# HGRN intra-block scan levels: repacking the two widest levels in PSUM, and the matching TensorE pacing and VectorE evacuation

A Trainium2 kernel in raw Bass, reviewed for correctness before it was run.

## The reference

~~~python
import math
import jax, jax.numpy as jnp
from jax import lax
import numpy as np
D_MODEL = 1024
BATCH = 1
SEQ = 2048
DEPTH = 1
D_MIX = D_MODEL
HG_HEADS = 4
HG_DK = 128
HG_DV = 128
HG_WIDTH = HG_HEADS * HG_DV
HG_CHUNK = 64
AT_HEADS = 8
AT_HEAD_DIM = 64
AT_WIDTH = AT_HEADS * AT_HEAD_DIM
DILATED_PATTERNS = ((128, 1), (512, 4), (2048, 16))
ATT_BLOCK = 128
ROPE_THETA = 10000.0
NORM_EPS = 1e-6
IN_SPLITS = (HG_HEADS * HG_DK, HG_HEADS * HG_DK, HG_WIDTH, HG_WIDTH,
             AT_WIDTH, AT_WIDTH, AT_WIDTH, AT_WIDTH)
IN_COLS = sum(IN_SPLITS)
kernel_name = "hgrn2_dilated_attn_parallel_hybrid"
def rms_norm(x, w):
    xf = x.astype(jnp.float32)
    y = xf * lax.rsqrt(jnp.mean(xf * xf, axis=-1, keepdims=True) + NORM_EPS)
    return y * w.astype(jnp.float32)
def rope(x, positions):
    half = x.shape[-1] // 2
    inv_freq = 1.0 / (ROPE_THETA ** (jnp.arange(half, dtype=jnp.float32) / half))
    ang = positions.astype(jnp.float32)[:, None] * inv_freq[None, :]
    cos = jnp.cos(ang)[:, None, :]
    sin = jnp.sin(ang)[:, None, :]
    x1, x2 = x[..., :half], x[..., half:]
    return jnp.concatenate([x1 * cos - x2 * sin, x2 * cos + x1 * sin], axis=-1)
def hgrn2_mixer(q, f_logit, i, lb):
    B, S, H, DK = q.shape
    DV = i.shape[-1]
    C = HG_CHUNK
    nC = S // C
    log_f = jnp.logaddexp(jnp.log(lb), jnp.log1p(-lb) + jax.nn.log_sigmoid(f_logit))
    k = -jnp.expm1(log_f)
    q = jax.nn.silu(q)
    def chunks(t):
        return t.reshape(B, nC, C, H, t.shape[-1]).transpose(1, 0, 3, 2, 4)
    causal = (jnp.arange(C)[:, None] >= jnp.arange(C)[None, :])[:, :, None]
    def step(state, inp):
        qc, kc, vc, gc = inp
        b = jnp.cumsum(gc, axis=2)
        o_inter = jnp.einsum('bhck,bhkv->bhcv', qc * jnp.exp(b), state)
        diff = b[:, :, :, None, :] - b[:, :, None, :, :]
        decay = jnp.exp(jnp.where(causal, diff, -jnp.inf))
        scores = jnp.einsum('bhtk,bhtsk,bhsk->bhts', qc, decay, kc)
        o_intra = jnp.einsum('bhts,bhsv->bhtv', scores, vc)
        b_last = b[:, :, -1:, :]
        k_dec = kc * jnp.exp(b_last - b)
        new_state = jnp.exp(b_last[:, :, 0, :])[..., None] * state + \
            jnp.einsum('bhsk,bhsv->bhkv', k_dec, vc)
        return new_state, o_inter + o_intra
    state0 = jnp.zeros((B, H, DK, DV), jnp.float32)
    _, out = lax.scan(step, state0, (chunks(q), chunks(k), chunks(i), chunks(log_f)))
    return out.transpose(1, 0, 3, 2, 4).reshape(B, S, H, DV)
def dilated_window_attention(q, k, v, window, dilation):
    B, S, H, Dh = q.shape
    span = window // dilation
    assert span <= ATT_BLOCK
    BLK = ATT_BLOCK
    L = S // dilation
    nb = -(-L // BLK)
    Lp = nb * BLK
    def to_sub(t):
        t = t.reshape(B, L, dilation, H, Dh).transpose(0, 2, 3, 1, 4)
        return jnp.pad(t, ((0, 0), (0, 0), (0, 0), (0, Lp - L), (0, 0)))
    def band(t):
        tp = jnp.pad(t, ((0, 0), (0, 0), (0, 0), (BLK, 0), (0, 0)))
        tp = tp.reshape(B, dilation, H, nb + 1, BLK, Dh)
        return jnp.concatenate([tp[:, :, :, :-1], tp[:, :, :, 1:]], axis=-2)
    qb = to_sub(q).reshape(B, dilation, H, nb, BLK, Dh)
    kb = band(to_sub(k))
    vb = band(to_sub(v))
    s = jnp.einsum('bdhnqc,bdhnkc->bdhnqk', qb, kb) * (Dh ** -0.5)
    qi = jnp.arange(BLK)[:, None]
    kj = jnp.arange(2 * BLK)[None, :]
    dist = qi + BLK - kj
    key_idx = jnp.arange(nb)[:, None, None] * BLK + kj[None] - BLK
    valid = (dist >= 0)[None] & (dist <= span)[None] & (key_idx >= 0)
    s = jnp.where(valid, s, -jnp.inf)
    m = jnp.max(s, axis=-1, keepdims=True)
    p = jnp.exp(s - m)
    l = jnp.sum(p, axis=-1, keepdims=True)
    o = jnp.einsum('bdhnqk,bdhnkc->bdhnqc', p, vb) / l
    lse = (m + jnp.log(l))[..., 0]
    o = o.reshape(B, dilation, H, Lp, Dh)[:, :, :, :L].transpose(0, 3, 1, 2, 4).reshape(B, S, H, Dh)
    lse = lse.reshape(B, dilation, H, Lp)[..., :L].transpose(0, 3, 1, 2).reshape(B, S, H)
    return o, lse
def setup_inputs(seed: int = 0) -> dict:
    key = jax.random.key(seed)
    ks = jax.random.split(key, 8)
    x = jax.random.normal(ks[0], (BATCH, SEQ, D_MODEL), jnp.float32)
    norm_w = 1.0 + 0.02 * jax.random.normal(ks[1], (DEPTH, D_MODEL), jnp.float32)
    w_in = jax.random.normal(ks[2], (DEPTH, D_MODEL, IN_COLS), jnp.float32) * D_MODEL ** -0.5
    hgrn_lb_logits = 0.5 * jax.random.normal(ks[3], (DEPTH + 1, HG_HEADS * HG_DK), jnp.float32)
    hg_norm_w = 1.0 + 0.02 * jax.random.normal(ks[4], (DEPTH, HG_HEADS * HG_DV), jnp.float32)
    w_out = jax.random.normal(ks[5], (DEPTH, D_MIX, D_MODEL), jnp.float32) * D_MIX ** -0.5
    final_norm_w = 1.0 + 0.02 * jax.random.normal(ks[6], (D_MODEL,), jnp.float32)
    return {"x": x, "norm_w": norm_w, "w_in": w_in, "hgrn_lb_logits": hgrn_lb_logits,
            "hg_norm_w": hg_norm_w, "w_out": w_out, "final_norm_w": final_norm_w}
def reference(x, norm_w, w_in, hgrn_lb_logits, hg_norm_w, w_out, final_norm_w):
    B, S, _ = x.shape
    positions = jnp.arange(S, dtype=jnp.int32)
    lb_table = jnp.cumsum(jax.nn.softmax(hgrn_lb_logits.astype(jnp.float32), axis=0), axis=0)
    split_points = list(np.cumsum(IN_SPLITS)[:-1])
    h = x
    for layer in range(DEPTH):
        u = rms_norm(h, norm_w[layer])
        proj = jnp.einsum('bsd,dc->bsc', u, w_in[layer].astype(jnp.float32))
        hg_q, hg_f, hg_i, hg_z, at_q, at_k, at_v, at_z = jnp.split(proj, split_points, axis=-1)
        lb = jnp.clip(lb_table[layer], 1e-6, 1.0 - 1e-6).reshape(HG_HEADS, HG_DK)
        o_hg = hgrn2_mixer(hg_q.reshape(B, S, HG_HEADS, HG_DK),
                           hg_f.reshape(B, S, HG_HEADS, HG_DK),
                           hg_i.reshape(B, S, HG_HEADS, HG_DV), lb)
        g = hg_norm_w[layer].astype(jnp.float32).reshape(HG_HEADS, HG_DV)
        o_hg = o_hg * lax.rsqrt(jnp.mean(o_hg * o_hg, axis=-1, keepdims=True) + NORM_EPS) * g
        o_hg = o_hg.reshape(B, S, HG_WIDTH) * jax.nn.silu(hg_z)
        q = rope(at_q.reshape(B, S, AT_HEADS, AT_HEAD_DIM), positions)
        k = rope(at_k.reshape(B, S, AT_HEADS, AT_HEAD_DIM), positions)
        v = at_v.reshape(B, S, AT_HEADS, AT_HEAD_DIM)
        outs, lses = [], []
        for window, dilation in DILATED_PATTERNS:
            o_i, lse_i = dilated_window_attention(q, k, v, window, dilation)
            outs.append(o_i)
            lses.append(lse_i)
        mix_w = jax.nn.softmax(jnp.stack(lses, axis=0), axis=0)[..., None]
        o_at = jnp.sum(mix_w * jnp.stack(outs, axis=0), axis=0)
        o_at = o_at.reshape(B, S, AT_WIDTH) * jax.nn.silu(at_z)
        mixed = jnp.concatenate([o_hg, o_at], axis=-1)
        y = jnp.einsum('bsc,cd->bsd', mixed, w_out[layer].astype(jnp.float32))
        h = h + y.astype(h.dtype)
    return rms_norm(h, final_norm_w).astype(x.dtype)
_drawn_inputs = setup_inputs
def setup_inputs(seed=0):
    import zlib
    import numpy as np
    out = dict(_drawn_inputs(seed))
    spreads = {}
    factors = {'norm_w': 4.613, 'hgrn_lb_logits': 2.71, 'hg_norm_w': 7.514, 'final_norm_w': 2.738}
    for name, (base, spread) in spreads.items():
        noise = np.random.default_rng([zlib.crc32(name.encode()), seed]).standard_normal(out[name].shape)
        drawn = base * np.exp(spread * noise) if base else spread * noise
        out[name] = __import__('jax').numpy.asarray(drawn.astype(out[name].dtype))
    for name, factor in factors.items():
        out[name] = (out[name] * factor).astype(out[name].dtype)
    return out
~~~

## The kernel before

This version passed the check below.

Parts that the change does not touch are left out, as marked.

~~~python
import itertools
from contextlib import ExitStack
import numpy as np
import concourse.bass as bass
from concourse import mybir
F32 = mybir.dt.float32
F32R = mybir.dt.float32r
I32 = mybir.dt.int32
ALU = mybir.AluOpType
ACT = mybir.ActivationFunctionType
P = 128
SEQ, D = 2048, 1024
KT_N = D // P
TILES = SEQ // P
HG_UNITS, AT_UNITS = 4, 4
DENSE = HG_UNITS
AT_BLOCKS = AT_UNITS * 4
AT_TILES = AT_UNITS * 16
HG_PIECES = 4 * (2 * HG_UNITS + 3)
GC = 256
PIECES = 4
X_SLOTS = 4
Q_SLOTS = 3
NEAR_SLOTS = 3
FAR_SLOTS = 6
AT_SLOTS = 3
MX_SLOTS = 4
BLOCKS = 4
BT = SEQ // BLOCKS
CH = BT // P
HD = 64
EPS = 1e-6
PARTS = 8
LEVELS = 5
MASKED = -1e30
ONE = 1
HG_BLOCKS = HG_UNITS * BLOCKS
HG_TILES = ((3, 3, 3, 3), (4, 4, 4, 4), (4, 4, 4, 4), (2, 3, 6, 5))
SPLIT_AT = (1, 4, 7, 10)
def hg_steps():
    steps = [("N", 0, 0), ("G", 0, 0), ("G", 0, 1), ("P", 0, 0)] + [("V", 0, i) for i in range(2)]
    steps += [("G", 0, 2), ("G", 0, 3), ("K", 0, 0), ("L", 0, 0), ("P", 0, 1)]
    steps += [("V", 0, 2), ("V", 0, 3)] + [("T", 0, t) for t in range(4)]
    for n in range(HG_BLOCKS):
        u, b = divmod(n, BLOCKS)
        tile = sum(HG_TILES[u][:b]) + (4 if u == 0 else 0)
        tiles = [("T", u, tile + i) for i in range(HG_TILES[u][b])]
        steps.append(("M", u, b))
        if n + 1 < HG_BLOCKS:
            steps += [("K", *divmod(n + 1, BLOCKS)), ("L", *divmod(n + 1, BLOCKS))]
        if b == 0 and u > 0:
            steps += [("V", u, 2), ("V", u, 3)]
        if n + 2 < HG_BLOCKS:
            steps.append(("P", *divmod(n + 2, BLOCKS)))
        else:
            steps += tiles[:2]
# ... lines 57 to 70 left out
HG_STEPS = hg_steps()
# ... lines 72 to 89 left out
def far_runs(tile):
    runs, kk, many = [], 0, tile // CH % BLOCKS + 1
    while kk < many:
        run = min(many - kk, FAR_SLOTS - far_slot(tile, kk) % FAR_SLOTS)
        runs.append((kk, run))
        kk += run
    return runs
def far_loads(tile):
    return sum(len(far_runs(z)) for z in range(tile % 2, tile + 1, 2))
def build(nc, x, w_groups, w_units, w_out, norm_w, gate_g, lb_logits, final_w, rope, near_mask, far_mask, tri_masks, out):
    vg_dram = nc.dram_tensor("values_gates", (HG_UNITS, SEQ, GC), F32, kind="Internal").ap()
    v_dram = nc.dram_tensor("values", (2, SEQ, GC), F32, kind="Internal").ap()
    mixed_dram = nc.dram_tensor("mixed", (SEQ, D // 2), F32, kind="Internal").ap()
    at_dram = nc.dram_tensor("attended", (D // 2, SEQ), F32, kind="Internal").ap()
    wt_dram = nc.dram_tensor("mix_weights", (AT_BLOCKS, 2, 2, BT), F32, kind="Internal").ap()
    stat_dram = nc.dram_tensor("far_stats", (AT_BLOCKS, BT * 4), F32, kind="Internal").ap()
    with ExitStack() as ctx:
        BASE = 1152
        def at(name, start, shape, dt=F32):
            return nc.alloc_sbuf_tensor_at(name, [P] + list(shape), dt, offset=BASE + 4 * start)
        def sem(name):
            return ctx.enter_context(nc.semaphore(name))
        bank = [ctx.enter_context(nc.psum_tensor(f"bank{i}", [P, 512], F32)) for i in range(8)]
        U_HI, U_LO, W_AT, STAGE, IDENT, SG, VG, ROOM_AT, NW = 0, 16384, 32768, 40960, 41984, 42112, 42368, 42880, 57040
        ROOM = NW - ROOM_AT
# ... lines 115 to 149 left out
        q_in = r.take(BT)
        st = r.take(CH, P)
        k_tok = r.take(CH, P)
        states = [r.take(CH, P) for _ in range(2)]
# ... lines 154 to 196 left out
        w16, _ = take("w16", [2, 2, CH])
        u_raw = at("u_raw", U_LO, [KT_N, SEQ])
        wo_hi = [u_hi[:, :, 512 * s:512 * s + 512] for s in range(2)]
        wo_lo = [u_lo[:, :, 512 * s:512 * s + 512] for s in range(2)]
        wo_raw = [u_raw[:, :, 512 * s:512 * s + 512] for s in range(2)]
        strips = iter([U + SEQ * k + D + 512 * z for U in (U_HI, U_LO) for k in range(KT_N) for z in range(2)])
        def late(name, shape, dt=F32):
            where = [next(strips) for _ in range(int(np.prod(shape)) // 512)]
            assert where[-1] - where[0] < D
            return at(name, where[0], shape, dt)
        mT_hi = [late(f"mT_hi{s}", [KT_N, P], F32R) for s in range(2)]
        mT_lo = [late(f"mT_lo{s}", [KT_N, P], F32R) for s in range(2)]
        xr = [late(f"xr{s}", [D]) for s in range(MX_SLOTS)]
        hh = [late(f"hh{s}", [D]) for s in range(2)]
        hsq, fw = late("hsq", [D]), late("fw", [D])
        at_in = [late(f"at_in{s}", [4, P]) for s in range(AT_SLOTS)]
        mx = [late(f"mx{s}", [D // 2]) for s in range(MX_SLOTS)]
        last_gate = late("last_gate", [BT])
        ms_f, rs_f, o_half = at("ms_f", STAGE, [TILES]), at("rs_f", STAGE + TILES, [TILES]), at("o_half", STAGE + 2 * TILES, [1])
        def gate_of(n):
            return last_gate[:, :] if n == AT_BLOCKS - 1 else gate[:, :]
        def y_bank(t, half):
            return ((bank[0], bank[7]) if t == 0 or t % 2 else (bank[3], bank[6]))[half]
        def turn_bank(t):
            return (bank[0], bank[7])[t] if t < 2 else bank[1 + t % 2]
        const_ready, tri_landed, lb_landed = sem("const_ready"), sem("tri_landed"), sem("lb_landed")
        lb_step, lb_ready, g_landed = sem("lb_step"), sem("lb_ready"), sem("g_landed")
        x_landed0, x_landed1, xsq_done = sem("x_landed0"), sem("x_landed1"), sem("xsq_done")
        rstd_done, xn_done, xT_done = sem("rstd_done"), sem("xn_done"), sem("xT_done")
        un_done, uhi_done, ulo_done = sem("un_done"), sem("uhi_done"), sem("ulo_done")
        w_landed0, w_landed1, hi_done = sem("w_landed0"), sem("w_landed1"), sem("hi_done")
        lo_done, vz_ready, sig_done = sem("lo_done"), sem("vz_ready"), sem("sig_done")
        gate_done, gated, vg_stored0 = sem("gate_done"), sem("gated"), sem("vg_stored0")
        vg_stored1, q_ready, f_ready = sem("vg_stored1"), sem("q_ready"), sem("f_ready")
        sq_done, f_read, q_read = sem("sq_done"), sem("f_read"), sem("q_read")
        fk_ready, lev_ready, lev_mm = sem("fk_ready"), sem("lev_ready"), sem("lev_mm")
        lev_read, kt_mm, kt_read = sem("lev_read"), sem("kt_mm"), sem("kt_read")
        u_mm, st_ready, o_mm = sem("u_mm"), sem("st_ready"), sem("o_mm")
        osq_done, rs_done, out_done0 = sem("osq_done"), sem("rs_done"), sem("out_done0")
        out_done1, vg_loaded0, vg_loaded1 = sem("out_done1"), sem("vg_loaded0"), sem("vg_loaded1")
        out_stored0, out_stored1, cur_ready = sem("out_stored0"), sem("out_stored1"), sem("cur_ready")
        passed_sp, passed_dve, passed_pool = sem("passed_sp"), sem("passed_dve"), sem("passed_pool")
        lb_cur = sem("lb_cur")
# ... lines 240 to 272 left out
        AHEAD = 12
        def fillers(tile, first, many):
            at_ = AHEAD + 6 * tile + first
            return fill[at_:at_ + many]
        def dst_of(piece):
            if piece < HG_PIECES:
# ... lines 279 to 281 left out
            if piece < HG_PIECES + 2:
                kind, half = 2, piece - HG_PIECES
            else:
                kind, half = divmod((piece - HG_PIECES - 2) % 6, 2)
            st_ = stage[piece % 2][:, :, :].rearrange("p a b -> p (a b)").rearrange("p (k c) -> p k c", k=4)
            rows = slice(4 * half, 4 * half + 4)
            if kind == 2:
                return z_hi[:, rows, :], z_lo[:, rows, :], st_
            cols = slice(P * kind, P * kind + P)
            return w_hi[1][:, rows, cols], w_lo[1][:, rows, cols], st_
        def gather_keys(queue, n, heads=(0, 1)):
            cols = slice((n % BLOCKS) * BT, (n % BLOCKS + 1) * BT)
            for h in heads:
                for z in range(2):
                    queue.dma_start(ks[h][64 * z:64 * z + 64, cols].bitcast(F32),
                                    turned[z][64 + 32 * h:96 + 32 * h, :, :].bitcast(F32)).then_inc(ks_landed[h], 16)
        def first_raw(i):
            return stage[i][:, :, :] if i < 2 else w_raw[:, 2 * (i - 2):2 * (i - 2) + 2, :]
        def vz_bank(t, beside):
            if beside == "queries":
                return bank[0]
            return {"prologue": (bank[7], bank[0]), "hgrn": (bank[7], bank[5]), "dense": (bank[1], bank[2])}[beside][t % 2]
        def value_bank(u, t):
            return "queries" if u == HG_UNITS - 1 and t >= 5 and t % 2 else "hgrn"
        def unit_pieces(v):
            first = HG_PIECES + 2 + 6 * (v - 1)
            return range(first, first + 6)
        ctx.enter_context(nc.allow_non_contiguous_dma(reason="strips of 512 bytes and more"))
        block = ctx.enter_context(nc.Block())
        @block.sync
        def _(sp):
# ... lines 313 to 398 left out
            def load_near(T):
                v, t = divmod(T, TILES)
                src = v_dram[v // 2, t * P:(t + 1) * P, (v % 2) * P:(v % 2 + 1) * P]
                sp.dma_start(near_v[:, T % NEAR_SLOTS, :], src.rearrange("(m c) n -> c m n", c=CH))\
                    .then_inc(nv_landed[T % NEAR_SLOTS], 16)
            def load_far(T):
                v, t = divmod(T, TILES)
                for kk, many in far_runs(T):
                    z = far_slot(T, kk) % FAR_SLOTS
                    src = v_dram[v // 2, kk * BT:(kk + many) * BT, (v % 2) * P:(v % 2 + 1) * P]
                    sp.dma_start(far_v[:, z:z + many, :], src.rearrange("(k m c) n -> c m k n", c=CH, m=P)[T % CH])\
                        .then_inc(fv_landed[T % 2], 16)
            def gather_queries(n, h):
                for z in range(2):
                    src = turned[z][32 * h:32 * h + 32, :, :].bitcast(F32).rearrange("p a b -> p (a b)")
                    sp.dma_start(qd[(2 * n + h) % Q_SLOTS][64 * z:64 * z + 64, :, :].bitcast(F32).rearrange("p a b -> p (a b)"),
                                 src[:, None, :].to_broadcast([32, 2, 2 * BT])).then_inc(qd_landed[h], 16)
            load_piece(2 * DENSE + 2, 2)
            load_piece(2 * DENSE + 2, 3)
# ... lines 418 to 424 left out
            for t in range(TILES):
                phase1_store(DENSE + 1, t, True)
                if t == 5:
                    after(qk_lo, 1)
# ... lines 429 to 448 left out
            def widen_weights(n):
                after(wt_stored, 16 * (n + 1))
                after(b_read, min(n + 3, AT_BLOCKS))
                for h in range(2):
                    sp.dma_start(wide[HD * h:HD * h + HD, :, :], wt_dram[n, :, h, :][None, :, :].to_broadcast([HD, 2, BT]))\
# ... lines 454 to 541 left out
        def _(pe):
            def split_matmuls(dst, lhs_hi, lhs_lo, rhs_hi, rhs_lo, done, pieces=None):
                for k in range(KT_N):
# ... lines 545 to 551 left out
                    yield last
            def run(matmuls):
                for _ in matmuls:
                    pass
            def phase1_tile(U, t, beside):
                if t >= 2:
                    pe.wait_ge(sig_done, U * 16 + (t - 1))
                if beside == "queries":
                    pe.wait_ge(q_read, HG_BLOCKS + ONE)
                if beside == "hgrn" and t % 2:
                    pe.wait_ge(st_ready, steps_before("M", ("T", U - 1, t)) + ONE)
                sl = slice(t * P, (t + 1) * P)
                yield from split_matmuls(vz_bank(t, beside)[:, 0:GC],
                                         lambda k: u_hi[:, k, sl], lambda k: u_lo[:, k, sl],
                                         lambda k: w_hi[0][:, k, :], lambda k: w_lo[0][:, k, :], vz_ready,
                                         U * 8 if t == 0 else None)
            pe.wait_ge(const_ready, 16 + 1)
            pe.sem_inc(lev_mm, LEVELS)
            def x_transposes(t):
                pe.wait_ge(xn_done, t + 1)
                if t >= 2:
                    pe.wait_ge(un_done, t - 1)
                for k in range(KT_N):
                    last = nc.tensor.transpose(bank[1 + 2 * (t % 2) + k // 4][:, (k % 4) * P:(k % 4 + 1) * P],
                                               xn[t % 2][:, k * P:(k + 1) * P], ident[:, :])
                last.then_inc(xT_done, 1)
            def idle_transposes(many):
                for _ in range(many):
                    nc.tensor.transpose(bank[5][:, 0:P], ident[:, :], ident[:, :])
            idle_transposes(28)
            x_transposes(0)
            idle_transposes(12)
            x_transposes(1)
            for t in range(TILES):
                if 1 <= t < TILES - 2:
                    x_transposes(t + 2)
                pe.wait_ge(ulo_done, t + 1)
                matmuls = phase1_tile(0, t, "prologue")
                if t == 0:
                    run(itertools.islice(matmuls, 16))
                    x_transposes(2)
                run(matmuls)
            level_ops = [(base_k, base_q), (lev8, lev8), (lev16, lev16), (lev32, lev32), (lev64, lev64)]
            COMPACT = 3
            def queries(u, b):
                n = BLOCKS * u + b
                if n == 0:
                    pe.wait_ge(sig_done, TILES)
                sl = slice(b * BT, (b + 1) * BT)
                pe.wait_ge(q_read, u * 4 + (b + ONE))
                yield from split_matmuls(bank[0][:, :], lambda k: w_hi[1][:, k, 0:P], lambda k: w_lo[1][:, k, 0:P],
                                         lambda k: u_hi[:, k, sl], lambda k: u_lo[:, k, sl], q_ready,
                                         u * 8 + 4 if b == 0 else None)
            def forgets(u, b):
                sl = slice(b * BT, (b + 1) * BT)
                pe.wait_ge(f_read, u * 4 + (b + ONE))
                yield from split_matmuls(bank[1][:, :], lambda k: w_hi[1][:, k, P:GC], lambda k: w_lo[1][:, k, P:GC],
                                         lambda k: u_hi[:, k, sl], lambda k: u_lo[:, k, sl], f_ready)
            def scan_block(u, b, beside, many):
                pe.wait_ge(lev_ready, u * 4 + (b + 1 + ONE))
                pe.wait_ge(kt_read, u * 4 + (b + ONE))
                for c in range(CH):
                    last = nc.tensor.transpose(bank[4][:, c * P:(c + 1) * P], kb[:, c * P:(c + 1) * P], ident[:, :])
                last.then_inc(kt_mm, 1)
                for l, (ka, qa) in enumerate(level_ops):
                    pe.wait_ge(lev_read, u * (4 * LEVELS) + (b * LEVELS + l + 1))
                    for c in range(CH):
                        if l == COMPACT:
                            last = nc.tensor.matmul(bank[2 + l % 2][0:64, c * 64:(c + 1) * 64], ka[:, c * P:c * P + 64],
                                                    qa[:, c * P + 64:(c + 1) * P], start=True, stop=True)
                        elif 0 < l < LEVELS - 1:
                            later = qa[:, c * P:(c + 1) * P].rearrange("p (n s h) -> p n s h", s=2, h=4 << l)[:, :, 1, :]
                            last = nc.tensor.matmul(bank[2 + l % 2][:, c * P // 2:(c + 1) * P // 2],
                                                    ka[:, c * P:(c + 1) * P], later, start=True, stop=True)
                        elif l == 0:
                            last = nc.tensor.matmul(bank[2 + l % 2][:, c * P:(c + 1) * P], ka[:, c * P:(c + 1) * P],
                                                    qa[:, c * P:(c + 1) * P], start=True, stop=True)
                        else:
                            last = nc.tensor.matmul(bank[2 + l % 2][0:64, c * P + 64:(c + 1) * P],
                                                    ka[:, c * P:c * P + 64], qa[:, c * P + 64:(c + 1) * P],
                                                    start=True, stop=True)
                    last.then_inc(lev_mm, 1)
                    run(itertools.islice(beside, many))
                pe.wait_ge(kt_read, u * 4 + (b + 1 + ONE))
                pe.wait_ge(vg_loaded[b % 2], u * 32 + 16 * (b // 2 + 1))
                pe.wait_ge(st_ready, u * 4 + (b + ONE))
                pe.wait_ge(sig_done, TILES + steps_before("T", ("M", u, b)) // 2 * 2)
                for c in range(CH):
                    last = nc.tensor.matmul(bank[5][:, c * P:(c + 1) * P], k_tok[:, c, :], vg_blk[b % 2][:, c, 0:P],
                                            start=True, stop=True)
                last.then_inc(u_mm, 1)
                run(beside)
            def read_out(u, b):
                pe.wait_ge(st_ready, u * 4 + (b + 1 + ONE))
                pe.wait_ge(out_done0, u * 2 + (b + 1) // 2 + ONE)
                pe.wait_ge(out_done1, u * 2 + (b // 2 + ONE))
                for c in range(CH):
                    nc.tensor.matmul(bank[6][:, c * P:(c + 1) * P], st[:, c, :], vg_blk[b % 2][:, c, 0:P],
                                     start=True, stop=False)
                    last = nc.tensor.matmul(bank[6][:, c * P:(c + 1) * P], q_in[:, c * P:(c + 1) * P],
                                            states[b % 2][:, c, :], start=False, stop=True)
                last.then_inc(o_mm, 1)
            def value_tile(u, t):
                yield from phase1_tile(u + 1, t, value_bank(u, t))
            started = set()
            for at_, (kind, u, b) in enumerate(HG_STEPS):
                if kind == "P":
                    if (kind, u, b) not in started:
                        run(queries(u, b))
                    run(forgets(u, b))
                elif kind == "M":
                    after_it = next((k, v, z) for k, v, z in HG_STEPS[at_ + 1:] if k in "PT")
                    started.add(after_it)
                    if after_it[0] == "P":
                        scan_block(u, b, queries(*after_it[1:]), 3)
                    else:
                        scan_block(u, b, value_tile(*after_it[1:]), 5)
                elif kind == "O":
                    read_out(u, b)
                elif kind == "T" and (kind, u, b) not in started:
                    run(value_tile(u, b))
            def filler_matmuls(kind, n, part):
                v, b = divmod(n, BLOCKS)
                bk = bank[filler_bank(kind, n)]
                if part == 0:
                    if kind == "A":
                        pe.wait_ge(lo_done, HG_PIECES - 4 if v == 0 else unit_pieces(v)[2])
                        if n >= 1:
                            pe.wait_ge(a_read, 1)
                        if n >= 2:
                            pe.wait_ge(b_read, n)
                    elif kind == "B":
                        pe.wait_ge(lo_done, HG_PIECES - 4 if v == 0 else unit_pieces(v)[4])
                        if n >= 1:
                            pe.wait_ge(b_read, 1)
                        if n >= 2:
                            pe.wait_ge(z_done, n - 1)
                    else:
                        pe.wait_ge(lo_done, HG_PIECES + 2 if v == 0 else unit_pieces(v)[5] + 1)
                        pe.wait_ge(a_read, min(n + 2, AT_BLOCKS))
                        if n + 1 == AT_BLOCKS:
                            pe.wait_ge(b_read, AT_BLOCKS)
                sl = slice(b * BT, (b + 1) * BT)
                if kind == "Z":
                    wh, wl = z_hi[:, :, :], z_lo[:, :, :]
                else:
                    cols = slice(0, P) if kind == "A" else slice(P, GC)
                    wh, wl = w_hi[1][:, :, cols], w_lo[1][:, :, cols]
                k = part
# ... lines 701 to 706 left out
            def filler(kind, n, part):
                for _ in filler_matmuls(kind, n, part):
                    pass
            def output_matmuls(t, half, k):
                if k == 0:
                    pe.wait_ge(mlo_done, t + 1)
                    if t == 0:
                        pe.wait_ge(wo_lo_pool, 2 * half + 2)
                        pe.wait_ge(wo_lo_dve, 2 * half + 2)
                        if half == 1:
                            pe.wait_ge(mlo_done, 2)
                    elif t == 1:
                        pe.wait_ge(hsum_done, half + 1)
                    elif t == 2:
                        pe.wait_ge(s_taken, 4 * AT_TILES)
                        pe.wait_ge(o_read, AT_TILES)
                    else:
                        pe.wait_ge(hsum_done, 2 * (t - 2) + half + 1)
                bk = y_bank(t, half)
                yield nc.tensor.matmul(bk[:, :], mT_hi[t % 2][:, k, :], wo_hi[half][:, k, :], start=(k == 0), stop=False)
                yield nc.tensor.matmul(bk[:, :], mT_hi[t % 2][:, k, :], wo_lo[half][:, k, :], start=False, stop=False)
                last = nc.tensor.matmul(bk[:, :], mT_lo[t % 2][:, k, :], wo_hi[half][:, k, :], start=False, stop=(k == KT_N - 1))
                if k == KT_N - 1:
                    last.then_inc(y_ready, 1)
                yield last
            out_fill = [(t, half, k) for t, half in ((0, 0), (0, 1), (1, 0)) for k in range(KT_N)]
            def between(T, first, many):
                if T <= AT_TILES - 4:
                    return itertools.chain.from_iterable(filler_matmuls(*f) for f in fillers(T, first, many))
                at_ = 6 * (T - (AT_TILES - 3)) + first - 2
                return itertools.chain.from_iterable(output_matmuls(*f) for f in out_fill[max(at_, 0):at_ + many])
            def mixed_transposes(t):
                pe.wait_ge(mx_landed[t % MX_SLOTS], 16 * (t // MX_SLOTS + 1))
# ... lines 740 to 755 left out
            for t in range(TILES):
                run(phase1_tile(DENSE + 1, t, "dense"))
            for kind, n, part in fill[0:AHEAD]:
                filler(kind, n, part)
            def key_tiles(h, T):
# ... lines 761 to 766 left out
                return bass.AP(tensor=own.tensor, offset=own.offset + b * BT + 32 * j, ap=[own.ap[0], [step, 2], [P, CH], [1, 32]])
            def scores(T, beside):
                n, j = divmod(T, CH)
                v, g = divmod(n, BLOCKS)
# ... lines 771 to 782 left out
                def far_scores(h):
# ... lines 784 to 786 left out
                    for z in range(2):
                        next(beside, None)
                        last = nc.tensor.matmul(bank[2 + h][:, 0:P * (g + 1)], q[h][:, z, j::CH], keys, start=(z == 0), stop=(z == 1))
                    last.then_inc(s_ready, 1)
                if j == 0:
                    if g == 0 and n >= 1:
                        run(itertools.islice(beside, 5))
                    near_scores(0)
                    far_scores(0)
                    run(itertools.islice(beside, 2))
                    near_scores(1).then_inc(s_ready, 1)
                    far_scores(1)
                else:
# ... lines 800 to 802 left out
                    far_scores(1)
                for _ in beside:
                    pass
                if j == 1 and n >= 1:
# ... lines 807 to 831 left out
            def weigh(T):
# ... lines 833 to 836 left out
                for kk in range(lo, 2):
                    for h in range(2):
                        hs = slice(HD * h, HD * h + HD)
                        nc.tensor.matmul(bank[6][hs, near_o:near_o + P], near_v[:, (T - 1 + kk) % NEAR_SLOTS, hs], pT[0][:, 2 * h + kk, :],
                                         start=(kk == lo), stop=(kk == 1))
                pe.wait_ge(pt_far0, T + 1)
                pe.wait_ge(pt_near_far1, 2 * T + 2)
                for kk in range(g + 1):
                    for h in range(2):
                        hs = slice(HD * h, HD * h + HD)
                        last = nc.tensor.matmul(bank[6][hs, far_o:far_o + P], far_v[:, far_slot(T, kk) % FAR_SLOTS, hs], pT[1 + h][:, kk, :],
                                                start=(kk == 0), stop=(kk == g))
# ... lines 849 to 854 left out
            def turn_weights(n):
                pe.wait_ge(wts_ready, n + 1)
                pe.wait_ge(pt_far0, 4 * (n + 1))
                nc.tensor.matmul(bank[5][0:16, 0:P], w16[:, :, :, :].rearrange("p f h c -> p (f h c)"), ident[:, :],
                                 start=True, stop=True).then_inc(wt_mm, 1)
            for T in range(AT_TILES):
                scores(T, between(T, 0, 2))
# ... lines 862 to 904 left out
        def _(act):
# ... lines 906 to 914 left out
            def split_unit_hi(piece):
                hi, _, raw = dst_of(piece)
                act.wait_ge(w_landed[piece % 2], 16 * (piece // 2))
                nc.scalar.copy(hi, raw).then_inc(hi_done, 1)
            def phase1_tile(U, t, beside):
                vz = vz_bank(t, beside)
                act.wait_ge(vz_ready, U * 16 + (t + 1))
# ... lines 922 to 1020 left out
            def take_output(T):
# ... lines 1022 to 1027 left out
                half = 2 * P * (T % 2)
                nc.scalar.copy(o_nf[:, :, j * P:(j + 1) * P], bank[6][:, half:half + 2 * P].rearrange("p (f t) -> p f t", f=2)).then_inc(o_read, 1)
            def exp_differences(n):
                act.wait_ge(diff_done, n + 1)
# ... lines 1032 to 1104 left out
        def _(pool):
# ... lines 1106 to 1111 left out
            def split_unit_lo(piece):
                hi, lo, raw = dst_of(piece)
                pool.wait_ge(hi_done, piece + 1)
                nc.gpsimd.tensor_tensor(lo, raw, hi.bitcast(F32), ALU.subtract).then_inc(lo_done, 1)
            def phase1_tile(U, t, beside):
                z = vg_tile[t % 2][:, P:GC]
                if not (isinstance(U, int) and U >= HG_UNITS):
# ... lines 1119 to 1251 left out
        def _(dve):
# ... lines 1253 to 1270 left out
            for step in range(TILES + 2):
# ... lines 1272 to 1298 left out
                if step == 5:
# ... lines 1300 to 1305 left out
                    settle()
                    tick(nc.vector.tensor_scalar(lb_all, lb_all, 1e-6, 1.0 - 1e-6, ALU.max, ALU.min))
                    settle()
                    nc.vector.tensor_scalar(omlb_all, lb_all, -1.0, 1.0, ALU.mult, ALU.add).then_inc(lb_ready, 1)
            dve.wait_ge(ulo_done, TILES)
            tick(nc.vector.memset(st, 0.0))
            tick(nc.vector.memset(Rb, 1.0))
            dve.wait_ge(tri_landed, 16)
            dve.sem_inc(lev_read, 2)
            def halves(ap, h):
                v_ = ap.rearrange("p (n s h) -> p n s h", s=2, h=h)
# ... lines 1317 to 1321 left out
            def hg_part():
                for kind, u, b in HG_STEPS:
# ... lines 1324 to 1398 left out
                        settle()
                        dve.sem_inc(lev_ready, 1)
                    elif kind == "M":
                        dve.wait_ge(o_mm, u * 4 + (b + ONE))
                        if b == 0:
                            tick(nc.vector.memset(states[0][:, 0, :], 0.0))
                        for l in range(LEVELS):
                            dve.wait_ge(lev_mm, u * 20 + (5 * b + l + 1 + LEVELS))
                            dve.wait_ge(lev_read, u * 20 + (5 * b + l + 2))
                            dve.sem_inc(passed_dve, 1)
                            settle()
                            src = bank[2 + l % 2][:, :].rearrange("p (c t) -> p c t", c=CH)
                            half = bank[2 + l % 2][:, 0:BT // 2].rearrange("p (c t) -> p c t", c=CH)
                            if l == 0:
                                last = nc.vector.copy_predicated(st, tri[:, l:l + 1, :].to_broadcast([P, CH, P]), src)
                            elif l < 3:
                                h = 4 << l
                                sel = tri[:, l:l + 1, 0:P // 2].to_broadcast([P, CH, P // 2])
                                into = st.rearrange("p c (n s h) -> p c n s h", s=2, h=h)[:, :, :, 1, :]
                                last = nc.vector.copy_predicated(into, sel.rearrange("p c (n h) -> p c n h", h=h),
                                                                 half.rearrange("p c (n h) -> p c n h", h=h))
                            elif l == 3:
                                tick(nc.vector.tensor_copy(st[0:32, :, 32:64], half[0:32, :, 0:32]))
                                last = nc.vector.tensor_copy(st[64:96, :, 96:128], half[32:64, :, 32:64])
                            else:
                                last = nc.vector.tensor_copy(st[0:64, :, 64:128], src[0:64, :, 64:128])
                            last.then_inc(lev_read, 1)
                        dve.wait_ge(u_mm, u * 4 + (b + 1 + ONE))
                        for c in range(CH):
                            if b == BLOCKS - 1 and c == CH - 1:
                                continue
                            settle()
                            nxt = states[b % 2][:, c + 1, :] if c < CH - 1 else states[(b + 1) % 2][:, 0, :]
                            tick(nc.vector.scalar_tensor_tensor(out=nxt, in0=states[b % 2][:, c, :],
                                                                scalar=tot[128][:, c:c + 1],
                                                                in1=bank[5][:, c * P:(c + 1) * P],
                                                                op0=ALU.mult, op1=ALU.add))
                        dve.wait_ge(lev_read, u * 20 + (5 * b + LEVELS + 2))
                        settle()
                        dve.sem_inc(st_ready, 1)
                    elif kind == "Z":
                        dve.wait_ge(rs_done, u * 4 + (b + 1 + ONE))
                        for c in range(CH):
                            last = (nc.vector.scalar_tensor_tensor(
                                out=vg_blk[b % 2][:, c, P:GC], in0=bank[6][:, c * P:(c + 1) * P],
                                scalar=rs_o[:, c:c + 1], in1=vg_blk[b % 2][:, c, P:GC], op0=ALU.mult, op1=ALU.mult))
                        last.then_inc((out_done0, out_done1)[b % 2], 1)
# ... lines 1446 to 1479 left out
            def lows(T, far):
# ... lines 1481 to 1483 left out
                for h in range(2):
                    first = 2 if j == 0 else 1
                    dve.wait_ge(s_ready, 3 * T + (2 + h if far else first))
                    if T >= 1:
                        dve.wait_ge(pt_mm, 3 * (T - 1) + (2 + h if far else 1))
                    if far:
                        src, msk, dst = bank[2 + h][:, 0:P * (g + 1)], far_m[:, BT - P * (g + 1):], p_far[:, h, 0:P * (g + 1)]
                    else:
                        src, msk, dst = bank[1][:, h * 2 * P + lo:(h + 1) * 2 * P], near_m[:, lo:], p_near[:, h, lo:]
                    stt = (st_far if far else st_near)[n % 2]
                    nc.vector.tensor_tensor_reduce(out=dst, in0=src, in1=msk, scale=1.0, scalar=3e38, op0=ALU.add, op1=ALU.min,
                                                   accum_out=stt[:, j, h:h + 1]).then_inc(s_taken, 1)
            def take_far0(T):
# ... lines 1497 to 1500 left out
            def differences(n):
# ... lines 1502 to 1505 left out
                settle()
                tick(tt(top[:, :, :], near[:, :, 0:2], far[:, :, 0:2], ALU.min))
                settle()
                tick(tt(ea[:, :, :], top[:, :, :], near[:, :, 0:2], ALU.subtract))
# ... lines 1510 to 1529 left out
            def out_weights_lo(j):
                dve.wait_ge(wo_hi_done, j + 1)
                rows = slice(2 * (j % 4), 2 * (j % 4) + 2)
                tt(wo_lo[j // 4][:, rows, :], wo_raw[j // 4][:, rows, :], wo_hi[j // 4][:, rows, :].bitcast(F32), ALU.subtract)\
                    .then_inc(wo_lo_dve, 1)
# ... lines 1535 to 1539 left out
            def residual(z, q):
                dve.wait_ge(y_ready, 2 * z + q + 1)
                dve.wait_ge(xr_landed[z % MX_SLOTS], 16 * (z // MX_SLOTS + 1))
                if z >= 2:
                    dve.wait_ge(fin_stored[z % 2], 16 * (z // 2))
                cols = slice(512 * q, 512 * q + 512)
                tt(hh[z % 2][:, cols], y_bank(z, q)[:, :], xr[z % MX_SLOTS][:, cols], ALU.add).then_inc(hsum_done, 1)
            rope_a(0)
# ... lines 1548 to 1609 left out
def constants():
    half = HD // 2
    inv = (np.float32(1.0) / np.power(np.float32(10000.0), np.arange(half, dtype=np.float32) / np.float32(half))).astype(np.float32)
    ang = (np.arange(SEQ, dtype=np.float32)[:, None] * inv[None, :]).astype(np.float32)
# ... lines 1614 to 1629 left out
def kernel(x, norm_w, w_in, hgrn_lb_logits, hg_norm_w, w_out, final_norm_w):
# ... lines 1631 to 1664 left out
    args = [nc.dram_tensor(k, a.shape, mybir.dt.from_np(a.dtype), kind="ExternalInput").ap() for k, a in arrays.items()]
    out = nc.dram_tensor("out_0", (SEQ, D), F32, kind="ExternalOutput").ap()
# ... lines 1667 to 1670 left out
~~~

## The change

The two widest scan levels each need only a 64 by 64 score block per chunk. The change packs them side by side in bank 3, with even chunks on partitions 0 to 63 and odd chunks on partitions 64 to 127, and `level_cols` gives each level its own 128 columns. TensorE can then issue both levels back to back under one `lev_read` wait, and the filler matmuls that ran after them move up behind the first three levels. VectorE copies the two partition halves into the even and odd chunks of `st`.

~~~diff
--- before.py
+++ after.py
@@ -31,8 +31,9 @@
 HD = 64
 EPS = 1e-6
 PARTS = 8
 LEVELS = 5
+COMPACT = 3
 MASKED = -1e30
 ONE = 1
 HG_BLOCKS = HG_UNITS * BLOCKS
 HG_TILES = ((3, 3, 3, 3), (4, 4, 4, 4), (4, 4, 4, 4), (2, 3, 6, 5))
@@ -214,8 +215,11 @@
         last_gate = late("last_gate", [BT])
         ms_f, rs_f, o_half = at("ms_f", STAGE, [TILES]), at("rs_f", STAGE + TILES, [TILES]), at("o_half", STAGE + 2 * TILES, [1])
         def gate_of(n):
             return last_gate[:, :] if n == AT_BLOCKS - 1 else gate[:, :]
+        def level_cols(l, i):
+            first = P * (l - COMPACT) + 64 * i
+            return slice(first, first + 64)
         def y_bank(t, half):
             return ((bank[0], bank[7]) if t == 0 or t % 2 else (bank[3], bank[6]))[half]
         def turn_bank(t):
             return (bank[0], bank[7])[t] if t < 2 else bank[1 + t % 2]
@@ -591,9 +595,8 @@
                     run(itertools.islice(matmuls, 16))
                     x_transposes(2)
                 run(matmuls)
             level_ops = [(base_k, base_q), (lev8, lev8), (lev16, lev16), (lev32, lev32), (lev64, lev64)]
-            COMPACT = 3
             def queries(u, b):
                 n = BLOCKS * u + b
                 if n == 0:
                     pe.wait_ge(sig_done, TILES)
@@ -613,26 +616,24 @@
                 for c in range(CH):
                     last = nc.tensor.transpose(bank[4][:, c * P:(c + 1) * P], kb[:, c * P:(c + 1) * P], ident[:, :])
                 last.then_inc(kt_mm, 1)
                 for l, (ka, qa) in enumerate(level_ops):
-                    pe.wait_ge(lev_read, u * (4 * LEVELS) + (b * LEVELS + l + 1))
+                    pe.wait_ge(lev_read, u * (4 * LEVELS) + (b * LEVELS + min(l, COMPACT) + 1))
                     for c in range(CH):
-                        if l == COMPACT:
-                            last = nc.tensor.matmul(bank[2 + l % 2][0:64, c * 64:(c + 1) * 64], ka[:, c * P:c * P + 64],
+                        if l >= COMPACT:
+                            half = slice(64 * (c % 2), 64 * (c % 2) + 64)
+                            last = nc.tensor.matmul(bank[3][half, level_cols(l, c // 2)], ka[:, c * P:c * P + 64],
                                                     qa[:, c * P + 64:(c + 1) * P], start=True, stop=True)
-                        elif 0 < l < LEVELS - 1:
+                        elif l > 0:
                             later = qa[:, c * P:(c + 1) * P].rearrange("p (n s h) -> p n s h", s=2, h=4 << l)[:, :, 1, :]
                             last = nc.tensor.matmul(bank[2 + l % 2][:, c * P // 2:(c + 1) * P // 2],
                                                     ka[:, c * P:(c + 1) * P], later, start=True, stop=True)
-                        elif l == 0:
+                        else:
                             last = nc.tensor.matmul(bank[2 + l % 2][:, c * P:(c + 1) * P], ka[:, c * P:(c + 1) * P],
                                                     qa[:, c * P:(c + 1) * P], start=True, stop=True)
-                        else:
-                            last = nc.tensor.matmul(bank[2 + l % 2][0:64, c * P + 64:(c + 1) * P],
-                                                    ka[:, c * P:c * P + 64], qa[:, c * P + 64:(c + 1) * P],
-                                                    start=True, stop=True)
                     last.then_inc(lev_mm, 1)
-                    run(itertools.islice(beside, many))
+                    if l < COMPACT:
+                        run(itertools.islice(beside, many))
                 pe.wait_ge(kt_read, u * 4 + (b + 1 + ONE))
                 pe.wait_ge(vg_loaded[b % 2], u * 32 + 16 * (b // 2 + 1))
                 pe.wait_ge(st_ready, u * 4 + (b + ONE))
                 pe.wait_ge(sig_done, TILES + steps_before("T", ("M", u, b)) // 2 * 2)
@@ -662,11 +663,11 @@
                 elif kind == "M":
                     after_it = next((k, v, z) for k, v, z in HG_STEPS[at_ + 1:] if k in "PT")
                     started.add(after_it)
                     if after_it[0] == "P":
-                        scan_block(u, b, queries(*after_it[1:]), 3)
+                        scan_block(u, b, queries(*after_it[1:]), 5)
                     else:
-                        scan_block(u, b, value_tile(*after_it[1:]), 5)
+                        scan_block(u, b, value_tile(*after_it[1:]), 8)
                 elif kind == "O":
                     read_out(u, b)
                 elif kind == "T" and (kind, u, b) not in started:
                     run(value_tile(u, b))
@@ -1416,13 +1417,19 @@
                                 sel = tri[:, l:l + 1, 0:P // 2].to_broadcast([P, CH, P // 2])
                                 into = st.rearrange("p c (n s h) -> p c n s h", s=2, h=h)[:, :, :, 1, :]
                                 last = nc.vector.copy_predicated(into, sel.rearrange("p c (n h) -> p c n h", h=h),
                                                                  half.rearrange("p c (n h) -> p c n h", h=h))
-                            elif l == 3:
-                                tick(nc.vector.tensor_copy(st[0:32, :, 32:64], half[0:32, :, 0:32]))
-                                last = nc.vector.tensor_copy(st[64:96, :, 96:128], half[32:64, :, 32:64])
                             else:
-                                last = nc.vector.tensor_copy(st[0:64, :, 64:128], src[0:64, :, 64:128])
+                                src = bank[3][:, level_cols(l, 0).start:level_cols(l, CH // 2).start].rearrange("p (c t) -> p c t", t=64)
+                                for z in range(2):
+                                    into = st.rearrange("p (i z) t -> p z i t", z=2)[:, z]
+                                    if l == COMPACT:
+                                        tick(nc.vector.tensor_copy(into[0:32, :, 32:64], src[64 * z:64 * z + 32, :, 0:32]))
+                                        last = nc.vector.tensor_copy(into[64:96, :, 96:128], src[64 * z + 32:64 * z + 64, :, 32:64])
+                                    else:
+                                        last = nc.vector.tensor_copy(into[0:64, :, 64:128], src[64 * z:64 * z + 64, :, :])
+                                    if z == 0:
+                                        tick(last)
                             last.then_inc(lev_read, 1)
                         dve.wait_ge(u_mm, u * 4 + (b + 1 + ONE))
                         for c in range(CH):
                             if b == BLOCKS - 1 and c == CH - 1:
~~~

## The check

The check is the build for the chip, then a run in the instruction-level simulator with its race detector on. The run must end, and the outputs must be finite and agree with the reference within bounds. The ways it can end:

A. it passes
B. a data race: two accesses to the same memory (SBUF, PSUM or DRAM) that nothing orders, a PSUM bank conflict among them
C. a semaphore race: a wait that different increments can meet, or an increment or clear that is not ordered with a wait and can change what the wait sees
D. deadlock or hang: instructions wait on each other for ever, whether the build finds the cycle, the simulator stops, or the run times out
E. NaN or inf turns up in an output or on the way
F. wrong values: finite, but they differ from the reference by more than the check allows
G. a read of memory that was never written or still holds another tile's data, or an access out of bounds
H. the build refuses the kernel: no space, an operand or instruction that the hardware rules do not allow, or a check of the builder such as low-precision accumulation
I. the chip stops the program with an error

## The review, before the run

**Layout.** With CH = 4, level 3 writes columns 0–127 of bank 3 and level 4 writes columns 128–255. Chunk c lands on partitions `64*(c%2)` and column block `c//2`. The reader's `src` spans `level_cols(l, 0).start` to `level_cols(l, 2).start`, which is 0:128 or 128:256. `"p (i z) t -> p z i t"` selects c = 2i+z, so the mapping agrees. Shapes match at [32,2,32] and [64,2,64]. Partition starts are 0, 32, 64 and 96. Every element read has been written.

**PSUM flags.** Each level matmul is a closed group (`start=True, stop=True`). Clearing bank bits therefore cannot damage an open accumulation.

**Bank reuse by address.** `lev_read` starts at 2. Level 3's wait, `5b + 3 + 1`, means levels 0 and 1 of this block have been read, so level 1's columns 0–255 of bank 3 are free. Level 4 uses the same threshold through `min(l, COMPACT)`. It no longer touches bank 2, so level 2 is safe. The next block's level 1 is covered because `lev_ready` for b+1 follows M(b) on VectorE.

**VectorE completion.** The added copies are ticked and the final one increments `lev_read`. The next level calls `settle()`. After level 4, `settle()` precedes `dve.sem_inc(st_ready, 1)`. There is still one `lev_read` increment per level, so totals stay at 5 per block.

**Filler pacing.** Most blocks run 3×5 = 15 query matmuls before level 3, up from 9. The last two blocks run 3×8 = 24 value-tile matmuls, the whole tile if it has three per k. The generators start at the same place, after level 0. Query k = 4 was already consumed before `u_mm`, so its weights cannot depend on anything VectorE does after `u_mm`. Those value tiles have t = 5 and 11, so they carry no piece waits. No wait cycle appears.

**Least trusted place: bank 3 during levels 3 and 4.** Previously level 3 was in bank 3 and level 4 in bank 2, so reading one never met writing the other. Now both are in bank 3.

- TensorE finishes level 3 with `last.then_inc(lev_mm, 1)`. The filler call is guarded by `if l < COMPACT`, so level 4 follows immediately. Its `lev_read` threshold equals the one level 3 has just passed, so it does not block.
- VectorE's gate is unchanged: `dve.wait_ge(lev_mm, u * 20 + (5 * b + l + 1 + LEVELS))`. In block 0, level 3 waits for 9, exactly level 3's own increment. Level 4 brings the value to 10, and nothing makes VectorE wait for 10 before its level-3 copies.
- VectorE can therefore read bank 3 columns 0–127 on all four quadrants while TensorE writes columns 128–255 of the same bank on the same quadrants. No semaphore orders the two in either direction.

Disjoint columns do not help. The Trainium skill's PSUM page says TensorE and VectorE may not touch the same bank and quadrant at once, and it measured the collision at disjoint columns too. The timing makes overlap likely. VectorE has probably drained level 2 during the five or eight fillers and is waiting on `lev_mm`, so it starts as level 4's four matmuls run.

The rest of the kernel appears to keep this rule. In `lows`, near scores for j = 0 wait for `first = 2`, so both halves of bank 1 are complete before either is read. `vz_bank` alternates whole banks although a tile fills only half of one.

A sound version would make the level-3 read wait for level 4's `lev_mm` value, or keep level 4 in another bank.

**Remaining doubt.** The detector might compare bytes only. The alternating halves of bank 6 in `take_output` hint at that, but the waits there are not shown. If the level operands were float32r, outputs at partition 64 could be refused; their dtype is also not shown.

A 0.19, B 0.70, C 0.02, D 0.02, E 0.01, F 0.02, G 0.01, H 0.02, I 0.01

Forecast: B

## The result

The version failed with a data race.

~~~text
PsumBankConflict: PSUM bank conflict (core 0): DVE READ(bank3) and the earlier PE WRITE(bank3) both use PSUM bank 3, partitions 0-31, and nothing orders them: the earlier instruction is PE instruction #782 and engine DVE is only synchronized with PE instructions through #779. Two engines may not access one 2048-byte PSUM bank within the same 32-partition quadrant at the same time, reads included and whether or not their bytes overlap (here partitions 0-63 on PE and 0-31 on DVE): the bank is one single-ported RAM per partition and the hardware does not arbitrate. On trn2 the NEFF runs to completion and NRT reports TRAINIUM_NC_ERROR_TYPE_PSUM_COLLISION (NRT_EXEC_COMPLETED_WITH_ERR, code 1004), a colliding read can return corrupted data and a colliding Activation or DVE write is mostly dropped; measured for every pairing of a PE write, an Activation read or write and a DVE read or write in one block, clean across quadrants and across banks. Order the two with a semaphore wait, or put them on different banks. (neuron-cc's scheduler fences such pairs, in a pass concourse does not run; Tile serializes the accesses to each PSUM bank.)
Prior Instruction I-2201 :  PE Matmult out=[dt.float32@bank3_set+192:[[512, 64], [1, 64]]] in=[dt.float32@room_64_set+8166:[[14160, 128], [1, 64]], dt.float32@room_64_set+8102:[[14160, 128], [1, 64]]] start_tensor_calc=True stop_tensor_calc=True tile_size=(128, 64) tile_position=(0, 0) 
Current Instruction I-14245 : DVE TensorCopy wait:S[dve_step]>=39 out=[dt.float32@room_64_set+8902:[[14160, 32], [256, 2], [1, 32]]] in=[dt.float32@bank3_set:[[512, 32], [64, 2], [1, 32]]]  update:S[dve_step]++1
~~~

## The repair

A later version passed the same check. Against the failing version:

~~~diff
--- before.py
+++ after.py
@@ -1398,19 +1398,19 @@
                                 tick(tt(i1, q1, bc(tot[h], 0, h)))
                                 tick(nc.vector.tensor_copy(i0, q0))
                         settle()
                         dve.sem_inc(lev_ready, 1)
                     elif kind == "M":
                         dve.wait_ge(o_mm, u * 4 + (b + ONE))
                         if b == 0:
                             tick(nc.vector.memset(states[0][:, 0, :], 0.0))
                         for l in range(LEVELS):
-                            dve.wait_ge(lev_mm, u * 20 + (5 * b + l + 1 + LEVELS))
+                            dve.wait_ge(lev_mm, u * 20 + (5 * b + (l + 1 if l < COMPACT else LEVELS) + LEVELS))
                             dve.wait_ge(lev_read, u * 20 + (5 * b + l + 2))
                             dve.sem_inc(passed_dve, 1)
                             settle()
                             src = bank[2 + l % 2][:, :].rearrange("p (c t) -> p c t", c=CH)
                             half = bank[2 + l % 2][:, 0:BT // 2].rearrange("p (c t) -> p c t", c=CH)
                             if l == 0:
                                 last = nc.vector.copy_predicated(st, tri[:, l:l + 1, :].to_broadcast([P, CH, P]), src)
                             elif l < 3:
                                 h = 4 << l
~~~

## Why

The change puts both wide levels in bank 3. Levels 3 and 4 now write `bank[3][half, level_cols(l, c // 2)]`, level 3 in columns 0 to 127 and level 4 in columns 128 to 255. Even chunks use partitions 0 to 63 and odd chunks use 64 to 127. Before the change, `bank[2 + l % 2]` put level 3 in bank 3 and level 4 in bank 2.

The VectorE gate was left as it was: `dve.wait_ge(lev_mm, u * 20 + (5 * b + l + 1 + LEVELS))`. Because `pe.sem_inc(lev_mm, LEVELS)` starts the count at 5, the level-3 gate for u = 0, b = 0 is 9. That is the value level 3's own last matmul produces, and level 4 produces 10. VectorE may therefore start the level-3 copies while level 4 is still being written.

Nothing orders the pair in the other direction either. Level 4 waits for `b * LEVELS + min(l, COMPACT) + 1`, which is 5b + 4. With `lev_read` starting at 2, that guarantees the reads of levels 0 and 1 of this block and no later one.

The tool's two instructions decode to this pair. The PE write is at `bank3_set+192`, 64 partitions by 64 columns, tile position (0, 0). Column 192 is `level_cols(4, 1)`, and the lower partition half means an even chunk, so it is level 4, chunk 2. The DVE read starts at column 0 and takes 32 partitions, two blocks 64 apart and 32 columns each. That is `src[64 * z:64 * z + 32, :, 0:32]` with z = 0 at level 3.

Chunk 3 writes partitions 64 to 127, so chunk 2 is the last level-4 write that touches partitions 0 to 31. If each matmul counts as one PE instruction and the wait as none, chunk 2 at #782 puts level 3's last matmul at #779, which is how far DVE is synchronized.

The repair changes one line. The gate becomes `(l + 1 if l < COMPACT else LEVELS) + LEVELS`. For level 3 the block-0 value rises from 9 to 10. For level 4 it is unchanged, since l + 1 already equals LEVELS. The increment is attached to level 4's last matmul, so the level-3 copies now follow every bank 3 write of the block.

The next PE write to bank 3 among the scan levels is level 1 of the next block. It waits for `lev_read` 5(b + 1) + 2 = 5b + 7, the value after all five reads of block b, so that direction was already closed.

No cycle results. Level 4 on PE needs only the reads of levels 0 and 1, and VectorE makes those before it reaches the new wait. This is a real ordering and not merely a silenced check. It costs VectorE a wait of up to four matmuls, and the later version passed.

The chunk-to-partition mapping, the extra `tick(last)`, the filler counts 5 and 8 and the move of `COMPACT` did not cause the fault. Dropping the fillers after level 3 brings the two accesses closer in time, but fillers are not an ordering. Restoring the old level-4 threshold would not cure it: 5b + 5 means levels 0 to 2 read, and level 3's read is 5b + 6.

The message does not name the block. Counting PE's printed transposes and matmuls in program order, with three matmuls per k in `split_matmuls` (whose body is left out) and waits as none, puts #779 at the last level-3 matmul of the first block, u = 0 and b = 0. The evidence does not show whether the accesses coincide in time on hardware.

## On a chip

Yes, if the two accesses meet in time: the Trainium skill's PSUM page says a TensorE write and a VectorE read in one bank and 32-partition quadrant raise `PSUM_COLLISION` even at disjoint columns. The run then ends with status 1004, and the colliding read can return wrong scores. No chip run is shown, so how often the overlap would occur is open.

## The review in hindsight

The review was right, and it named the pair the tool reported. The deciding step was putting numbers on the unchanged gate: "In block 0, level 3 waits for 9, exactly level 3's own increment. Level 4 brings the value to 10, and nothing makes VectorE wait for 10 before its level-3 copies." It also checked the other direction, noting that level 4's threshold equals the one level 3 had just passed.

Before that it had cleared reuse by address, and it did not let this settle the matter, because a bank conflict does not need shared bytes. The first fix it proposed, making the level-3 read wait for level 4's `lev_mm` value, is what the repair does.

One of its remaining doubts was that the detector "might compare bytes only". The message settles this: "reads included and whether or not their bytes overlap".

## What to carry to other kernels

When results that alternated between two PSUM banks are packed into one, recompute every wait on both engines by bank and 32-partition quadrant, not by column. A reader's wait that covers only its own data no longer suffices once the producer goes on, without waiting for that read, to write the rest of the bank in the same quadrants. The later write and the read then need an order between them, for example a wait for the last write before the first read, unless they share no bank and quadrant; a bank that the later write moves to needs the same check. Put numbers on the wait for each packed piece, and check both directions, including the first write of the next trip.
